# A change to a kernel

A Trainium2 kernel in Tile for eight cores. Each change is traced through the code before it is run; then its result is given, and at the end why.

## The inputs

From the reference program:

~~~python
D_MODEL = 2048
BATCH = 1
SEQ = 512
DEPTH = 1
CHUNK = 64
D_MIX = D_MODEL
D_REC = D_MIX // 2
REC_BLOCKS = 8
REC_BLOCK_W = D_REC // REC_BLOCKS
CONV_W = 4
LRU_C = 8.0
D_ATT = D_MIX - D_REC
HEAD_DIM = 128
N_HEADS = D_ATT // HEAD_DIM
Q_BLOCK = 128
D_FF = -(-8 * D_MODEL // (3 * 256)) * 256
D_IN = 2 * D_REC + 3 * D_ATT + N_HEADS
EPS = 1e-6
kernel_name = "hymba_rglru_fox_adaln_block"
_drawn_inputs = setup_float32
def setup_float32(seed: int = 0) -> dict:
    key = jax.random.key(0)
    ks = jax.random.split(key, 24)
    f32 = jnp.float32
    nrm = lambda k, shape, s: jax.random.normal(k, shape, f32) * s
    a0 = jax.random.uniform(ks[10], (DEPTH, D_REC), f32, 0.9, 0.999)
    return {
        'x': jax.random.normal(ks[0], (BATCH, SEQ, D_MODEL), f32),
        'c': jax.random.normal(ks[1], (BATCH, D_MODEL), f32),
        'w_ada': nrm(ks[2], (DEPTH, D_MODEL, 6 * D_MODEL), 0.5 * D_MODEL ** -0.5),
        'b_ada': nrm(ks[3], (DEPTH, 6 * D_MODEL), 0.02),
        'g_mix': 1.0 + nrm(ks[4], (DEPTH, D_MODEL), 0.02),
        'w_in': nrm(ks[5], (DEPTH, D_MODEL, D_IN), D_MODEL ** -0.5),
        'conv_w': nrm(ks[6], (DEPTH, CONV_W, D_REC), CONV_W ** -0.5),
        'conv_b': nrm(ks[7], (DEPTH, D_REC), 0.02),
        'w_gate_a': nrm(ks[8], (DEPTH, REC_BLOCKS, REC_BLOCK_W, REC_BLOCK_W), REC_BLOCK_W ** -0.5),
        'b_gate_a': nrm(ks[9], (DEPTH, D_REC), 0.02),
        'w_gate_x': nrm(ks[11], (DEPTH, REC_BLOCKS, REC_BLOCK_W, REC_BLOCK_W), REC_BLOCK_W ** -0.5),
        'b_gate_x': nrm(ks[12], (DEPTH, D_REC), 0.02),
        'lru_logit': jnp.log(a0) - jnp.log1p(-a0),
        'b_forget': 2.0 + nrm(ks[13], (DEPTH, N_HEADS), 0.5),
        'g_q': 1.0 + nrm(ks[14], (DEPTH, HEAD_DIM), 0.02),
        'g_k': 1.0 + nrm(ks[15], (DEPTH, HEAD_DIM), 0.02),
        'g_out_rec': 1.0 + nrm(ks[16], (DEPTH, D_REC), 0.02),
        'g_out_att': 1.0 + nrm(ks[17], (DEPTH, D_ATT), 0.02),
        'w_out': nrm(ks[18], (DEPTH, D_MIX, D_MODEL), D_MIX ** -0.5),
        'g_ffn': 1.0 + nrm(ks[19], (DEPTH, D_MODEL), 0.02),
        'w_up': nrm(ks[20], (DEPTH, D_MODEL, 2 * D_FF), D_MODEL ** -0.5),
        'w_down': nrm(ks[21], (DEPTH, D_FF, D_MODEL), D_FF ** -0.5),
    }
def setup_float32(seed=0):
    import zlib
    import numpy as np
    out = dict(_drawn_inputs(seed))
    spreads = {}
    factors = {'g_mix': 8.0,
     'conv_b': 5.128,
     'b_gate_a': 25.655,
     'b_gate_x': 24.035,
     'g_q': 8.0,
     'g_k': 8.0,
     'g_out_rec': 25.243,
     'g_out_att': 24.831,
     'g_ffn': 8.0}
    for name, (base, spread) in spreads.items():
        noise = np.random.default_rng([zlib.crc32(name.encode()), seed]).standard_normal(out[name].shape)
        drawn = base * np.exp(spread * noise) if base else spread * noise
        out[name] = __import__('jax').numpy.asarray(drawn.astype(out[name].dtype))
    for name, factor in factors.items():
        out[name] = (out[name] * factor).astype(out[name].dtype)
    return out
def setup_inputs():
    return {k: jnp.asarray(v).astype(jnp.bfloat16) for k, v in setup_float32(0).items()}
~~~

## The kernel

This version passes the check below. Parts that the changes do not touch are left out, as marked.

~~~python
import concourse.bass as bass
import concourse.tile as tile
from concourse import mybir
from concourse.masks import make_causal_mask, make_identity
BF = mybir.dt.bfloat16
F32 = mybir.dt.float32
AF = mybir.ActivationFunctionType
OP = mybir.AluOpType
AX = mybir.AxisListType
ALL8 = ("core_a", "core_b", "hbm")
GROUPS = [list(range(8))]
D = 2048
SEQ = 512
CH = 256
NCH = SEQ // CH
TPC = CH // 128
KT = D // 128
FFL = 704
NFT = 5
EPS = 1e-6
DEPTH = 4
def input_shard_spec():
# ... lines 23 to 28 stand in the diff
        "g_out_rec": (None, ALL8),
        "g_out_att": (None, ALL8),
        "g_ffn": (None, ALL8),
        "b_forget": (None, ALL8),
        "w_gate_a": (None, ALL8, None, None),
        "w_gate_x": (None, ALL8, None, None),
        "w_out": (None, None, ALL8),
        "w_down": (None, None, ALL8),
    }
def kernel(tc: tile.TileContext, ins: dict, outs: list) -> None:
    nc = tc.nc
    out = outs[0]
    V, S, PE, G = nc.vector, nc.scalar, nc.tensor, nc.gpsimd
    def gather(dst, src, pat, sizes=None):
        with tc.collective(replica_groups=GROUPS, shared_outs=[dst], sems=1) as cc:
            (recv,) = cc.sems
            inc = cc.remote_dma_broadcast_einops(dst, src, remote_sem=recv, repeat=pat, sizes=sizes)
            cc.wait_inc(recv, inc, acquire=[dst])
    chain = []
    def sync_on(i, on, why):
        tc.add_manual_dep(i.ins, on.ins.name,
                          mybir.DependencyInfo(mybir.DependencyClass.Sync, mybir.DependencyReason.DATA), reason=why)
    def load(dst, src, after=None):
        i = nc.sync.dma_start(out=dst, in_=src)
        if len(chain) >= DEPTH:
            sync_on(i, chain[-DEPTH], "bound the loads in flight")
        if after is not None:
            sync_on(i, after, "keep the queue short for an exchange")
        chain.append(i)
        return i
    def load4(dst, src, after=None):
        for h in range(4):
            load(dst[:, 4 * h:4 * h + 4, :], src[:, 4 * h:4 * h + 4, :], after)
    ET = mybir.EngineType
    S.preload_act_table_set("natural_log_exp_and_others")
    with tc.manual_schedule(engines={ET.PE, ET.Pool, ET.SP}), \
         tc.sbuf_pool(name="big", bufs=1) as big, \
         tc.sbuf_pool(name="cst", bufs=1) as cst, \
         tc.sbuf_pool(name="wk", bufs=1) as wk, \
         tc.psum_pool(name="ps", bufs=1) as ps:
        pid = nc.sync.partition_id()
        pid_g = nc.gpsimd.partition_id()
        ident = cst.tile([128, 128], BF, name="ident")
        make_identity(nc, ident[:])
        identf = cst.tile([128, 128], F32, name="identf")
        V.tensor_copy(out=identf[:], in_=ident[:])
        mask = cst.tile([128, 128], BF, name="mask")
        make_causal_mask(nc, mask[:], mask_val=-1e30)
        onesb = cst.tile([128, 128], BF, name="onesb")
        V.memset(onesb[:], 1.0)
        onesf = cst.tile([128, 128], F32, name="onesf")
        V.memset(onesf[:], 1.0)
        epsb = cst.tile([128, 1], F32, name="epsb")
        V.memset(epsb[:], EPS)
        oneb = cst.tile([128, 1], F32, name="oneb")
# ... lines 84 to 123 stand in the diff
        G.dma_start(out=bf_b[:], in_=ins["b_forget"][0:1, 0:1].to_broadcast([128, 1]))
        wga = cst.tile([128, 128], BF, name="wga")
        wgx = cst.tile([128, 128], BF, name="wgx")
        G.dma_start(out=wga[:], in_=ins["w_gate_a"][0, 0])
        G.dma_start(out=wgx[:], in_=ins["w_gate_x"][0, 0])
        wa2 = [big.tile([128, 16, 2, 256], BF, name="wa2a", tag="ova"), big.tile([128, 16, 2, 256], BF, name="wa2b", tag="ovb")]
# ... lines 130 to 145 stand in the diff
            for r in range(8):
                base = r * FFL
                load(wdn[:, r * 5:r * 5 + 5, :], ins["w_down"][0, base:base + 640].rearrange("(i p) n -> p i n", p=128))
            for r in range(8):
                base = r * FFL
                load(wdn[16 * r:16 * r + 16, 40:44, :], ins["w_down"][0, base + 640:base + 704].rearrange("(a p) n -> p a n", p=16))
            return wdn
        def rstd_from(dst, ss, n, w):
            t = wk.tile([128, w], F32, name="rst_t", bufs=2)
            S.activation(out=t[:], in_=ss, func=AF.Ln, bias=epsb[:], scale=1.0 / n)
            S.activation(out=dst, in_=t[:], func=AF.Exp, scale=-0.5)
        ce = cst.tile([128, 16], F32, name="ce")
        V.tensor_scalar(out=ce[:], in0=c_s[:], scalar1=-40.0, scalar2=None, op0=OP.max)
        S.activation(out=ce[:], in_=ce[:], func=AF.Exp, scale=-1.0)
        V.tensor_scalar(out=ce[:], in0=ce[:], scalar1=1.0, scalar2=None, op0=OP.add)
        V.reciprocal(out=ce[:], in_=ce[:])
        V.tensor_tensor(out=ce[:], in0=ce[:], in1=c_s[:], op=OP.mult)
# ... lines 163 to 187 stand in the diff
        rb = [cst.tile([128, CH], F32, name=f"rb{c}") for c in range(NCH)]
        def bc_x(c):
            pb = ps.tile([128, CH], F32, name="prb", tag="mm", bufs=5)
            for j in range(TPC):
                dg = wk.tile([128, 128], F32, name="dg", bufs=2)
# ... lines 193 to 228 stand in the diff
        cw = lambda i: col2[:, i:i + 1]
        CONVB, BGA, BGX, LRU, GREC, GATT, GQ, GK, GFF, BADA = 4, 5, 6, 7, 8, 9, 10, 11, 12, 14
        sp = cst.tile([128, 4], F32, name="sp")
        S.activation(out=sp[:, 0:1], in_=cw(LRU), func=AF.Abs)
        S.activation(out=sp[:, 1:2], in_=sp[:, 0:1], func=AF.Exp, scale=-1.0)
        S.activation(out=sp[:, 2:3], in_=sp[:, 1:2], func=AF.Ln, bias=oneb[:])
        V.tensor_scalar(out=sp[:, 3:4], in0=cw(LRU), scalar1=-1.0, scalar2=0.0, op0=OP.mult, op1=OP.max)
        V.tensor_tensor(out=sp[:, 3:4], in0=sp[:, 3:4], in1=sp[:, 2:3], op=OP.add)
        nsp = cst.tile([128, 2], F32, name="nsp")
        V.tensor_scalar(out=nsp[:, 0:1], in0=sp[:, 3:4], scalar1=-8.0, scalar2=None, op0=OP.mult)
        V.tensor_scalar(out=nsp[:, 1:2], in0=sp[:, 3:4], scalar1=-16.0, scalar2=None, op0=OP.mult)
        gqs = cst.tile([128, 1], F32, name="gqs")
        V.tensor_scalar(out=gqs[:], in0=cw(GQ), scalar1=cw(GK), scalar2=128 ** -0.5, op0=OP.mult, op1=OP.mult)
        bfc = cst.tile([128, 1], F32, name="bfc")
        V.tensor_copy(out=bfc[:], in_=bf_b[:])
        cws = cst.tile([128, 1], F32, name="cws")
        V.tensor_reduce(out=cws[:], in_=col2[:, 0:4], axis=AX.X, op=OP.add)
        qn = cst.tile([128, SEQ], F32, name="qn")
        kn = cst.tile([128, SEQ], F32, name="kn")
        vs = cst.tile([128, 4, 128], BF, name="vs")
        ncum = cst.tile([1, SEQ], F32, name="ncum")
        xrb = cst.tile([128, 3 + SEQ], F32, name="xrb")
        hrec = cst.tile([128, SEQ], F32, name="hrec")
        yS = [cst.tile([128, CH + 4], F32, name=f"yS{c}") for c in range(NCH)]
# ... lines 253 to 259 stand in the diff
            V.tensor_tensor(out=q0[:], in0=p[:], in1=rb[c][:], op=OP.mult)
            return q0
        bias = cst.tile([128, 8], F32, name="bias")
        BQ, BK, BV, BX, BY, BVG, CBX, FB = range(8)
        def shift_bias(off, col):
            pb = ps.tile([128, 2], F32, name="pbias", tag="sm", bufs=1)
            for k in range(KT):
                PE.matmul(pb[:], win[:, k, off:off + 128], sh1b[:, k, :], start=(k == 0), stop=(k == KT - 1))
            V.tensor_reduce(out=bias[:, col:col + 1], in_=pb[:], axis=AX.X, op=OP.add)
        bc = lambda i: bias[:, i:i + 1]
        def norm_a(q0, b):
            sq = wk.tile([128, CH], BF, name="sq", tag="b1", bufs=4)
            S.activation(out=sq[:], in_=q0[:], func=AF.Square, bias=b)
            return sq
        def norm_b(c, q0, sq, b, g, dst):
            sl = slice(c * CH, c * CH + CH)
            pb = ps.tile([128, CH], F32, name="pb", tag="mm", bufs=5)
            PE.matmul(pb[:], onesb[:], sq[:], start=True, stop=True)
            ln = wk.tile([128, CH], F32, name="lnq", tag="f1", bufs=9)
            S.activation(out=ln[:], in_=pb[:], func=AF.Ln, bias=epsb[:], scale=1.0 / 128)
            S.activation(out=ln[:], in_=ln[:], func=AF.Exp, scale=-0.5)
            V.scalar_tensor_tensor(out=dst[:, sl], in0=q0[:], scalar=b, in1=ln[:], op0=OP.add, op1=OP.mult)
            if g is not None:
# ... lines 283 to 296 stand in the diff
            PE.matmul(pb[:], onesf[:], fs[:], start=True, stop=True)
            V.tensor_tensor(out=bc(FB), in0=pb[:], in1=bfc[:], op=OP.add)
        def forget(c):
            sl = slice(c * CH, c * CH + CH)
            z = zt[c]
            za = wk.tile([128, TPC], F32, name="za", bufs=2)
            S.activation(out=za[:], in_=z[:], func=AF.Abs)
            S.activation(out=za[:], in_=za[:], func=AF.Exp, scale=-1.0)
            S.activation(out=za[:], in_=za[:], func=AF.Ln, bias=oneb[:])
            lf = wk.tile([128, TPC], F32, name="lf", bufs=2)
            V.scalar_tensor_tensor(out=lf[:], in0=z[:], scalar=0.0, in1=za[:], op0=OP.min, op1=OP.subtract)
            return lf
        def forget_b(c, lf):
            sl = slice(c * CH, c * CH + CH)
            pr = ps.tile([1, CH], F32, name="pr", tag="sm", bufs=1)
            for j in range(TPC):
                PE.transpose(pr[0:1, j * 128:j * 128 + 128], lf[:, j:j + 1], identf[:])
            V.tensor_tensor_scan(out=ncum[0:1, sl], data0=onesf[0:1, 0:1].to_broadcast([1, CH]), data1=pr[:],
                                 initial=(0.0 if c == 0 else ncum[0:1, c * CH - 1:c * CH]), op0=OP.mult, op1=OP.subtract)
# ... lines 316 to 325 left out
        def put_ss(c, j, sq):
            pq = ps.tile([128, TPC], F32, name="pq", tag="sm", bufs=1)
            for t in range(TPC):
                PE.matmul(pq[:, t:t + 1], sq[:, t * 128:t * 128 + 128], onesb[:, 0:1], start=True, stop=True)
            ssv = yS[c][:, CH:CH + 4]
            V.tensor_copy(out=ssv[:, j * TPC:(j + 1) * TPC], in_=pq[:])
        def scores(c):
            res = []
            for j in range(TPC):
                qt = c * TPC + j
                kl = (qt + 1) * 128
                sc = ps.tile([128, SEQ], F32, name="sc", tag="mm", bufs=5)
                PE.matmul(sc[:, 0:kl], qn[:, qt * 128:qt * 128 + 128], kn[:, 0:kl], start=True, stop=False)
                PE.matmul(sc[:, 0:kl], onesf[0:1, :], ncum[0:1, 0:kl], start=False, stop=False)
                PE.matmul(sc[:, kl - 128:kl], ident[:], mask[:], start=False, stop=True)
                mx = wk.tile([128, 1], F32, name="mx", bufs=2)
                V.tensor_reduce(out=mx[:], in_=sc[:, 0:kl], axis=AX.X, op=OP.max, negate=True)
                pr = wk.tile([128, SEQ], BF, name="prob", bufs=2)
                sm = wk.tile([128, 1], F32, name="sm_", bufs=2)
                S.activation(out=pr[:, 0:kl], in_=sc[:, 0:kl], func=AF.Exp, bias=mx[:], accum_out=sm[:])
                res.append((kl, pr, sm))
            return res
        def values(c, res):
            pts = []
            for j, (kl, pr, sm) in enumerate(res):
                V.reciprocal(out=sm[:], in_=sm[:])
                V.tensor_scalar(out=pr[:, 0:kl], in0=pr[:, 0:kl], scalar1=sm[:], scalar2=None, op0=OP.mult)
                n = kl // 128
                tp = ps.tile([128, 4, 128], BF, name="tpp", tag="tp", bufs=2)
                for kt in range(n):
                    PE.transpose(tp[:, kt, :], pr[:, kt * 128:kt * 128 + 128], ident[:])
                pT = wk.tile([128, 4, 128], BF, name="pT", bufs=2)
                V.tensor_copy(out=pT[:, 0:n, :], in_=tp[:, 0:n, :])
                pts.append((n, pT))
            return pts
        def values_b(c, pts):
            py = ps.tile([128, CH], F32, name="py", tag="mm", bufs=5)
            for j, (n, pT) in enumerate(pts):
                for kt in range(n):
                    PE.matmul(py[:, j * 128:j * 128 + 128], vs[:, kt, :], pT[:, kt, :], start=(kt == 0), stop=(kt == n - 1))
            return put_y(c, 1, py[:], cw(GATT), bc(BV), bc(BVG))
# ... lines 367 to 373 stand in the diff
            u = wk.tile([128, CH], F32, name="u", tag="u", bufs=1)
            S.activation(out=u[:], in_=xrb[:, 3 + o:3 + o + CH], func=AF.Identity, scale=cw(3), bias=bc(CBX))
            for k in range(3):
                V.scalar_tensor_tensor(out=u[:], in0=xrb[:, o + k:o + k + CH], scalar=cw(k), in1=u[:], op0=OP.mult, op1=OP.add)
            ub = wk.tile([128, CH], BF, name="ub", tag="b1", bufs=4)
            S.copy(out=ub[:], in_=u[:])
            return u, ub
        def rec_gates(c, ub):
            pg = ps.tile([128, 2, CH], F32, name="pg", tag="mm", bufs=5)
            PE.matmul(pg[:, 0, :], wga[:], ub[:], start=True, stop=True)
            PE.matmul(pg[:, 1, :], wgx[:], ub[:], start=True, stop=True)
            e = wk.tile([128, 2, CH], F32, name="e", bufs=1)
            for i in range(2):
                V.tensor_scalar(out=e[:, i, :], in0=pg[:, i, :], scalar1=cw(BGA + i), scalar2=-40.0, op0=OP.add, op1=OP.max)
            S.activation(out=e[:], in_=e[:], func=AF.Exp, scale=-1.0)
            S.activation(out=e[:], in_=e[:], func=AF.Ln, bias=oneb[:])
            return e
        def rec_gates_b(e):
            r = wk.tile([128, CH], F32, name="r", tag="f1", bufs=9)
            S.activation(out=r[:], in_=e[:, 0, :], func=AF.Exp, scale=-1.0)
            m = wk.tile([128, CH], F32, name="m", tag="f1", bufs=9)
# ... lines 395 to 402 left out
        def rec_gelu_a(c):
            pyr = proj(c, YO)
            if c == 0:
                shift_bias(YO, BY)
            y1 = unscale(c, pyr, "y1")
            V.tensor_scalar(out=y1[:], in0=y1[:], scalar1=bc(BY), scalar2=None, op0=OP.add)
            return y1
        def rec_gelu_b(y1):
            y2 = wk.tile([128, CH], F32, name="y2", tag="f1", bufs=9)
            S.activation(out=y2[:], in_=y1[:], func=AF.Square)
            V.tensor_scalar(out=y2[:], in0=y2[:], scalar1=0.044715 * 1.5957691216057308, scalar2=1.5957691216057308, op0=OP.mult, op1=OP.add)
            V.tensor_tensor(out=y2[:], in0=y2[:], in1=y1[:], op=OP.mult)
            V.tensor_scalar(out=y2[:], in0=y2[:], scalar1=-40.0, scalar2=None, op0=OP.max)
            return y2
        def rec_gelu_c(y1, y2):
            S.activation(out=y2[:], in_=y2[:], func=AF.Exp, scale=-1.0)
            S.activation(out=y2[:], in_=y2[:], func=AF.Ln, bias=oneb[:])
            S.activation(out=y2[:], in_=y2[:], func=AF.Exp, scale=-1.0)
            V.tensor_tensor(out=y2[:], in0=y2[:], in1=y1[:], op=OP.mult)
            return y2
        def rec_scan(c, u, a, m):
            o = c * CH
            sl = slice(o, o + CH)
            V.tensor_tensor(out=u[:], in0=u[:], in1=m[:], op=OP.mult)
            V.tensor_tensor_scan(out=hrec[:, sl], data0=a[:], data1=u[:], initial=(0.0 if c == 0 else hrec[:, o - 1:o]),
                                 op0=OP.mult, op1=OP.add)
        def rec_out(c, y2):
            V.tensor_tensor(out=y2[:], in0=y2[:], in1=hrec[:, c * CH:c * CH + CH], op=OP.mult)
            return put_y(c, 0, y2[:], cw(GREC))
# ... lines 432 to 434 left out
        def ada_vec(s):
            mp = ps.tile([128, 2, 2], F32, name="m2p", tag="sm", bufs=1)
            for j in range(2):
                for k in range(16):
                    PE.matmul(mp[:, j, :], wa2[s // 2][:, k, s % 2, j * 128:j * 128 + 128], cact[:, k, :],
                              start=(k == 0), stop=(k == 15))
            mv = m2[:, 2 * s:2 * s + 2]
            V.tensor_reduce(out=mv, in_=mp[:], axis=AX.X, op=OP.add)
            V.tensor_tensor(out=mv, in0=mv, in1=col2[:, BADA + 2 * s:BADA + 2 * s + 2], op=OP.add)
            if s == 2:
                V.scalar_tensor_tensor(out=s2[:], in0=mv, scalar=1.0, in1=col2[:, GFF:GFF + 2], op0=OP.add, op1=OP.mult)
        def ada_row(s):
            if True:
                pbc = ps.tile([128, 2, 128], F32, name="pbc", tag="mm", bufs=5)
                for j in range(2):
                    dg = wk.tile([128, 128], F32, name="dg", bufs=2)
# ... lines 451 to 457 stand in the diff
            return yr_
        def out_proj(c, yr_):
            ssr = wk.tile([128, 2 * TPC], F32, name="ssr", bufs=2)
            V.tensor_reduce(out=ssr[:], in_=yr_[:, :, CH:CH + 4].rearrange("p r c -> p c r"), axis=AX.X, op=OP.add)
            rs = wk.tile([128, 2 * TPC], F32, name="rsy", bufs=2)
            rstd_from(rs[:], ssr[:], 1024, 2 * TPC)
            ss2 = wk.tile([128, TPC], F32, name="ss2", bufs=2)
            first = []
            for t in range(TPC):
                tt = c * TPC + t
                po = ps.tile([128, 2, 256], F32, name="po", tag="mm", bufs=5)
                for j in range(2):
                    for r in range(8):
                        mi = PE.matmul(po[:, j, :], yr_[:, r, 0:CH].bitcast(BF)[:, j * CH + t * 128:j * CH + t * 128 + 128], wo[:, j * 8 + r, :],
                                       start=(r == 0), stop=(r == 7))
                        first.append(mi)
                w0 = wk.tile([128, 256], F32, name="w0", tag="f1", bufs=9)
                S.activation(out=w0[:], in_=po[:, 0, :], func=AF.Copy, scale=rs[:, t:t + 1])
                V.scalar_tensor_tensor(out=w0[:], in0=po[:, 1, :], scalar=rs[:, TPC + t:TPC + t + 1], in1=w0[:], op0=OP.mult, op1=OP.add)
                V.tensor_tensor(out=w0[:], in0=w0[:], in1=gtb[:, 0, :], op=OP.mult)
                V.tensor_tensor(out=x1[:, tt, :], in0=w0[:], in1=xs[:, tt, :], op=OP.add)
                jk = wk.tile([128, 256], BF, name="jk", tag="b1", bufs=4)
                S.activation(out=jk[:], in_=x1[:, tt, :], func=AF.Square, accum_out=ss2[:, t:t + 1])
            s2r = wk.tile([128, 8, TPC], F32, name="s2r", bufs=2)
            gather(s2r[:], ss2[:], "R p c -> S p R c")
            return s2r, first[0]
        def ffn_in(c, s2r):
            s2s = wk.tile([128, TPC], F32, name="s2s", bufs=2)
            V.tensor_reduce(out=s2s[:], in_=s2r[:].rearrange("p r c -> p c r"), axis=AX.X, op=OP.add)
            r2 = wk.tile([128, TPC], F32, name="r2", bufs=2)
            rstd_from(r2[:], s2s[:], D, TPC)
            xns = []
            for t in range(TPC):
                tt = c * TPC + t
                xn = wk.tile([128, 256], BF, name="xn2", bufs=2)
                V.tensor_scalar(out=xn[:], in0=x1[:, tt, :], scalar1=r2[:, t:t + 1], scalar2=None, op0=OP.mult)
# ... lines 494 to 499 stand in the diff
                    sent = PE.transpose(tp[:, j, t * 128:t * 128 + 128], xn[:, j * 128:j * 128 + 128], ident[:])
            for j in range(2):
                V.tensor_scalar(out=h2S[c][:, j, :], in0=tp[:, j, :], scalar1=s2[:, j:j + 1], scalar2=m2[:, 2 + j:3 + j],
                                op0=OP.mult, op1=OP.add)
            h2 = big.tile([128, 8, 2, CH], BF, name="h2R", tag="hT", bufs=2)
            gather(h2[:], h2S[c][:], "R p j c -> S p R j c")
            return h2, sent
        act = {}
        def up_proj(c, h2, table):
            aS = [wk.tile([128, 3, CH], BF, name="aSa"), wk.tile([128, 2, CH], BF, name="aSb")]
            aH = wk.tile([64, CH], BF, name="aH")
            aR = big.tile([128, NFT * 8 * CH], BF, name="aR", tag=("ova", "ovb")[c])
# ... lines 512 to 514 left out
            def mm(cols):
                p = ps.tile([128, CH], F32, name="pu", tag="mm", bufs=5)
                for k in range(KT):
                    PE.matmul(p[:], cols(k), h2[:, k // 2, k % 2, :], start=(k == 0), stop=(k == KT - 1))
# ... lines 519 to 543 left out
            V.tensor_tensor(out=aH[:], in0=sg[0:64, :], in1=ph[64:128, :], op=OP.mult)
            gather(aRv[1], aS[1][:], "R p i c -> S p R i c")
            gather(aRH[:], aH[:], "R (a p) c -> S (R p) a c", {"a": 4, "p": 16})
            yield
        def down_proj(c, aR, aRH):
            for t in range(TPC):
                tt = c * TPC + t
                pd = ps.tile([128, 256], F32, name="pd", tag="mm", bufs=5)
                sl = slice(t * 128, t * 128 + 128)
                n = 0
                for i in range(NFT):
                    for r in range(8):
                        PE.matmul(pd[:], aR[i // 3][:, r, i % 3, sl], wdn[:, r * 5 + i, :], start=(n == 0), stop=False)
                        n += 1
                for a in range(4):
                    PE.matmul(pd[:], aRH[:, a, sl], wdn[:, 40 + a, :], start=False, stop=(a == 3))
                o = wk.tile([128, 256], F32, name="o", tag="f1", bufs=9)
                V.tensor_tensor(out=o[:], in0=pd[:], in1=gtb[:, 1, :], op=OP.mult)
                ob = wk.tile([128, 256], BF, name="ob", tag="b1", bufs=4)
                V.tensor_tensor(out=ob[:], in0=o[:], in1=x1[:, tt, :], op=OP.add)
# ... lines 564 to 571 stand in the diff
            return q0, norm_a(q0, bc(BQ))
        def kproj(c):
            pk = proj(c, KO)
            if c == 0:
                shift_bias(KO, BK)
            k0 = unscale(c, pk)
            return k0, norm_a(k0, bc(BK))
        def qnorm(c, q):
            norm_b(c, *q, bc(BQ), gqs[:], qn)
        def knorm(c, k):
            norm_b(c, *k, bc(BK), None, kn)
        def row_scale(c):
# ... lines 584 to 646 stand in the diff
            next(up0)
            pts = values(1, res)
            a, m = rec_gates_b(e)
            y2 = rec_gelu_b(y1)
            next(up0)
            satt = values_b(1, pts)
# ... lines 653 to 670 stand in the diff
                pass
        for i, _ in enumerate(up_proj(1, h2b, True)):
            if i == 0:
                ada_vec(3)
            if i == 1:
                ada_row(3)
        down_proj(0, *act[0])
        down_proj(1, *act[1])
~~~

## The check

Each version is built for the chip and then run in the instruction-level simulator with its race detector on. The run must end, and the outputs must be finite and agree with the reference within bounds. A version can fail by a data race, a semaphore race, a deadlock, NaN or inf, wrong values, a read of memory that it has not written, or a refusal by the build. The simulator fills memory that was never written with NaN and refuses most reads of bytes that still belong to an earlier tile. Tile gives a tile its slot at its first write; tiles of one tag take their slots in the order in which the code first writes them, while other ready work may be reordered; a deadlock over slots is found when the kernel is built. The race detector takes semaphore waits and drains, with what follows from them, as order. Queue order serves between TensorE's matmuls and transposes, except in the row-tile case below; on another engine it does not order a compute instruction's write after an earlier compute instruction's read, whatever the distance. It also counts as data races, when nothing orders them, two engines on one PSUM bank and 32-partition quadrant, reads included; two matmuls from different row tiles of one tiling mode into one bank and quadrant; and two Pool instructions in which different Q7 cores both read or both write the same 16 partitions, the cores being counted from each operand's start partition. A wait on an engine's compute instruction covers its earlier compute instructions. Most reads of SBUF or PSUM bytes last written under another tensor's name are refused, padding included.

## Change 1, to the kernel above

~~~diff
--- before.py
+++ after.py
@@ -23,6 +23,7 @@
     return {
         "conv_w": (None, None, ALL8),
         "conv_b": (None, ALL8),
+        "g_mix": (None, ALL8),
         "b_gate_a": (None, ALL8),
         "b_gate_x": (None, ALL8),
         "lru_logit": (None, ALL8),
@@ -84,40 +85,31 @@
         V.memset(oneb[:], 1.0)
         c_s = cst.tile([128, 16], BF, name="c_s")
         S.dma_start(out=c_s[:], in_=ins["c"][0].rearrange("(p k) -> p k", k=16))
-        v1 = cst.tile([48, 128], BF, name="v1")
-        S.dma_start(out=v1[0:32, :], in_=ins["b_ada"][0, 0:4096].rearrange("(r c) -> r c", c=128))
-        S.dma_start(out=v1[32:48, :], in_=ins["g_mix"][0].rearrange("(r c) -> r c", c=128))
+        bada_v = ins["b_ada"][0].rearrange("(s r c) -> s r c", s=6, c=128)
+        v1 = cst.tile([6, 128], BF, name="v1")
+        G.dma_start(out=v1[0:2, :], in_=bada_v[1, bass.ds(pid_g * 2, 2), :])
+        G.dma_start(out=v1[2:4, :], in_=ins["g_mix"][0].rearrange("(r c) -> r c", c=128))
+        G.dma_start(out=v1[4:6, :], in_=bada_v[0, bass.ds(pid_g * 2, 2), :])
         v2 = cst.tile([22, 128], BF, name="v2")
         S.dma_start(out=v2[0:4, :], in_=ins["conv_w"][0])
         for i, nm in enumerate(["conv_b", "b_gate_a", "b_gate_x", "lru_logit", "g_out_rec", "g_out_att", "g_q", "g_k"]):
             S.dma_start(out=v2[4 + i:5 + i, :], in_=ins[nm][0:1, :])
-        xview = ins["x"][0].rearrange("(t p) d -> t p d", p=128)
-        xch = [big.tile([128, TPC, D], BF, name="xch", tag="xt", bufs=2) for _ in range(NCH)]
-        xt = [xch[t // TPC][:, t % TPC, :] for t in range(4)]
         wada = ins["w_ada"][0].rearrange("(p k) (s n) -> p k s n", k=16, s=6)
         xs = cst.tile([128, 4, 256], BF, name="xs")
         load(xs[:], ins["x"][0].rearrange("(t p) d -> p t d", p=128)[:, :, bass.ds(pid * 256, 256)])
         wa1 = big.tile([128, 16, 2, 256], BF, name="wa1", tag="ovb")
-        for s in range(2):
+        def load_wa1(s):
             load4(wa1[:, :, s, :], wada[:, :, s, bass.ds(pid * 256, 256)])
-        for t in range(TPC):
-            load(xt[t], xview[t])
+        load_wa1(1)
         win_v = ins["w_in"][0].rearrange("(k p) n -> p k n", p=128)
         win = big.tile([128, 16, 641], BF, name="win", tag="ovc")
         QO, KO, VO, FO, XO, YO = 0, 128, 256, 384, 385, 513
-        def load_win(off, base):
-            load4(win[:, :, off:off + 128], win_v[:, :, bass.ds(pid * 128 + base, 128)])
+        def load_win(off, base, after=None):
+            load4(win[:, :, off:off + 128], win_v[:, :, bass.ds(pid * 128 + base, 128)], after)
         with nc.allow_non_contiguous_dma(reason="one forget column"):
             load(win[:, :, FO:FO + 1], win_v[:, :, bass.ds(pid + 5120, 1)])
         load_win(XO, 0)
-        load_win(QO, 2048)
-        load_win(KO, 3072)
-        load_win(VO, 4096)
-        load_win(YO, 1024)
-        for t in range(TPC, 4):
-            load(xt[t], xview[t])
         G.dma_start(out=v2[12:14, :], in_=ins["g_ffn"][0].rearrange("(r c) -> r c", c=128))
-        bada_v = ins["b_ada"][0].rearrange("(s r c) -> s r c", s=6, c=128)
         for i in range(4):
             G.dma_start(out=v2[14 + 2 * i:16 + 2 * i, :], in_=bada_v[2 + i, bass.ds(pid_g * 2, 2), :])
         bf_b = cst.tile([128, 1], BF, name="bf_b")
@@ -130,16 +122,11 @@
         def load_wa2(s, after=None):
             load4(wa2[s // 2][:, :, s % 2, :], wada[:, :, 2 + s, bass.ds(pid * 256, 256)], after)
         wo = big.tile([128, 16, 256], BF, name="wo")
-        load_wa2(0)
-        load4(wo[:], ins["w_out"][0].rearrange("(k p) n -> p k n", p=128))
-        load_wa2(1)
-        load_wa2(2)
         wup = big.tile([128, 16, 2, FFL], BF, name="wup")
         wup_v = ins["w_up"][0].rearrange("(k p) (s n) -> p k s n", p=128, s=2)
         def load_up(lo, hi, after=None, halves=(0, 1)):
             for s in halves:
                 load4(wup[:, :, s, lo:hi], wup_v[:, :, s, bass.ds(pid * FFL + lo, hi - lo)], after)
-        load_up(0, 256)
         whf = cst.tile([128, 16, 128], BF, name="whf")
         def load_down():
             wdn = big.tile([128, 44, 256], BF, name="wdn", tag="ovc")
@@ -163,25 +150,54 @@
         cact = cst.tile([128, 16, 2], BF, name="cact")
         V.tensor_copy(out=cact[:, :, 0], in_=ce[:])
         V.tensor_tensor(out=cact[:, :, 1], in0=ce[:], in1=cact[:, :, 0], op=OP.subtract)
-        m1s = cst.tile([128, 8], F32, name="m1s")
+        hS = [cst.tile([128, CH + 4], F32, name=f"hS{c}", tag=f"hs{c}", bufs=1) for c in range(NCH)]
+        hT = [big.tile([128, 8, CH + 4], F32, name="hT", tag="hT", bufs=2) for _ in range(NCH)]
+        x1 = cst.tile([128, 4, 256], F32, name="x1")
         for t in range(4):
             jk = wk.tile([128, 256], BF, name="jk", tag="b1", bufs=4)
-            S.activation(out=jk[:], in_=xs[:, t, :], func=AF.Square, accum_out=m1s[:, 4 + t:5 + t])
-        m1p = ps.tile([128, 4, 2], F32, name="m1p", tag="sm", bufs=1)
-        for s in range(2):
+            S.activation(out=jk[:], in_=xs[:, t, :], func=AF.Square, accum_out=hS[0][:, CH + t:CH + t + 1])
+        pt = ps.tile([128, 128], BF, name="pt", tag="tp", bufs=2)
+        PE.transpose(pt[:, 0:6], v1[:], ident[0:6, 0:6])
+        col1 = cst.tile([128, 6], F32, name="col1")
+        V.tensor_copy(out=col1[:], in_=pt[:, 0:6])
+        xp = ps.tile([128, 2, 2, CH], BF, name="xp", tag="tp", bufs=2)
+        for c in range(NCH):
+            for j in range(2):
+                for t in range(TPC):
+                    PE.transpose(xp[:, c, j, t * 128:t * 128 + 128], xs[:, c * TPC + t, j * 128:j * 128 + 128], ident[:])
+        def gemv1(s):
+            mp = ps.tile([128, 2, 2], F32, name="m1p", tag="sm", bufs=1)
             for j in range(2):
                 for k in range(16):
-                    PE.matmul(m1p[:, 2 * s + j, :], wa1[:, k, s, j * 128:j * 128 + 128], cact[:, k, :],
-                              start=(k == 0), stop=(k == 15))
-        V.tensor_reduce(out=m1s[:, 0:4], in_=m1p[:], axis=AX.X, op=OP.add)
-        m1r = cst.tile([128, 8, 8], F32, name="m1r")
-        gather(m1r[:], m1s[:], "R p c -> S p R c")
-        pt = ps.tile([128, 128], BF, name="pt", tag="tp", bufs=2)
-        PE.transpose(pt[:, 0:48], v1[:], ident[0:48, 0:48])
-        col1 = cst.tile([128, 48], F32, name="col1")
-        V.tensor_copy(out=col1[:], in_=pt[:, 0:48])
-        hT = [big.tile([128, KT, CH], BF, name="hT", tag="hT", bufs=2) for _ in range(NCH)]
-        x1 = cst.tile([128, 4, 256], F32, name="x1")
+                    PE.matmul(mp[:, j, :], wa1[:, k, s, j * 128:j * 128 + 128], cact[:, k, :], start=(k == 0), stop=(k == 15))
+            mv = wk.tile([128, 2], F32, name="mv", bufs=2)
+            V.tensor_reduce(out=mv[:], in_=mp[:], axis=AX.X, op=OP.add)
+            return mv
+        mv = gemv1(1)
+        s1 = cst.tile([128, 2], F32, name="s1")
+        V.tensor_tensor(out=s1[:], in0=mv[:], in1=col1[:, 0:2], op=OP.add)
+        V.scalar_tensor_tensor(out=s1[:], in0=s1[:], scalar=1.0, in1=col1[:, 2:4], op0=OP.add, op1=OP.mult)
+        def send_h(c):
+            hv = hS[c][:, 0:CH].bitcast(BF)
+            S.activation(out=hv[:, 0:CH], in_=xp[:, c, 0, :], func=AF.Copy, scale=s1[:, 0:1])
+            return V.tensor_scalar(out=hv[:, CH:2 * CH], in0=xp[:, c, 1, :], scalar1=s1[:, 1:2], scalar2=None, op0=OP.mult)
+        with tc.high_priority():
+            sent = send_h(0)
+            gather(hT[0][:], hS[0][:], "R p c -> S p R c")
+        load_win(QO, 2048, sent)
+        load_wa1(0)
+        load_win(KO, 3072)
+        load_win(YO, 1024)
+        load_win(VO, 4096)
+        last_w = chain[-2]
+        load_wa2(0)
+        load4(wo[:], ins["w_out"][0].rearrange("(k p) n -> p k n", p=128))
+        load_wa2(1)
+        load_wa2(2)
+        load_up(0, 256)
+        def hk(c, k, lo=0, hi=CH):
+            o = (k % 2) * CH
+            return hT[c][:, k // 2, 0:CH].bitcast(BF)[:, o + lo:o + hi]
         ssx = cst.tile([128, 4], F32, name="ssx")
         rsx4 = cst.tile([128, 4], F32, name="rsx4")
         rsx = [rsx4[:, c * TPC:c * TPC + TPC] for c in range(NCH)]
@@ -193,36 +209,7 @@
                 V.tensor_scalar(out=dg[:], in0=identf[:], scalar1=rsx[c][:, j:j + 1], scalar2=None, op0=OP.mult)
                 PE.matmul(pb[:, j * 128:j * 128 + 128], onesf[:], dg[:], start=True, stop=True)
             return pb
-        def tr_x(c, kq, tag="tp"):
-            tp = ps.tile([128, 4, CH], BF, name="tpx", tag=tag, bufs={"tp": 2, "mm": 5}[tag])
-            for j in range(TPC):
-                for k in range(4):
-                    PE.transpose(tp[:, k, j * 128:j * 128 + 128],
-                                 xt[c * TPC + j][:, (kq * 4 + k) * 128:(kq * 4 + k + 1) * 128], ident[:])
-            return tp
-        def mod_x(c, kq, tp):
-            for i in range(4):
-                k = kq * 4 + i
-                if i == 3 or (i == 1 and kq % 2):
-                    S.activation(out=hT[c][:, k, :], in_=tp[:, i, :], func=AF.Copy, scale=s1[:, k:k + 1])
-                else:
-                    V.tensor_scalar(out=hT[c][:, k, :], in0=tp[:, i, :], scalar1=s1[:, k:k + 1], scalar2=None, op0=OP.mult)
-        tpx = [tr_x(0, kq, ("tp", "mm")[kq // 2]) for kq in range(4)]
-        sh1 = cst.tile([128, 16], F32, name="sh1")
-        s1 = cst.tile([128, 16], F32, name="s1")
-        V.tensor_tensor(out=s1[:].rearrange("p (r j) -> p r j", j=2), in0=m1r[:, :, 2:4],
-                        in1=col1[:, 16:32].rearrange("p (r j) -> p r j", j=2), op=OP.add)
-        V.scalar_tensor_tensor(out=s1[:], in0=s1[:], scalar=1.0, in1=col1[:, 32:48], op0=OP.add, op1=OP.mult)
-        V.tensor_reduce(out=ssx[:], in_=m1r[:, :, 4:8].rearrange("p r c -> p c r"), axis=AX.X, op=OP.add)
-        rstd_from(rsx4[:], ssx[:], D, 4)
-        for kq in range(4):
-            mod_x(0, kq, tpx[kq])
-        V.tensor_tensor(out=sh1[:].rearrange("p (r j) -> p r j", j=2), in0=m1r[:, :, 0:2],
-                        in1=col1[:, 0:16].rearrange("p (r j) -> p r j", j=2), op=OP.add)
-        sh1b = cst.tile([128, 16, 2], BF, name="sh1b")
-        V.tensor_copy(out=sh1b[:, :, 0], in_=sh1[:])
-        V.tensor_tensor(out=sh1b[:, :, 1], in0=sh1[:], in1=sh1b[:, :, 0], op=OP.subtract)
-        pt = ps.tile([128, 128], BF, name="pt", tag="tp", bufs=2)
+        pt = ps.tile([128, 128], BF, name="pt", tag="sm", bufs=1)
         PE.transpose(pt[:, 0:22], v2[:], ident[0:22, 0:22])
         col2 = cst.tile([128, 22], F32, name="col2")
         V.tensor_copy(out=col2[:], in_=pt[:, 0:22])
@@ -253,7 +240,7 @@
         def proj(c, off):
             p = ps.tile([128, CH], F32, name="pp", tag="mm", bufs=5)
             for k in range(KT):
-                PE.matmul(p[:], win[:, k, off:off + 128], hT[c][:, k, :], start=(k == 0), stop=(k == KT - 1))
+                PE.matmul(p[:], win[:, k, off:off + 128], hk(c, k), start=(k == 0), stop=(k == KT - 1))
             return p
         def unscale(c, p, name="q0"):
             q0 = wk.tile([128, CH], F32, name=name, tag="f1", bufs=9)
@@ -283,14 +270,20 @@
                 V.tensor_scalar(out=dst[:, sl], in0=dst[:, sl], scalar1=g, scalar2=None, op0=OP.mult)
         zt = [cst.tile([128, TPC], F32, name=f"zt{c}") for c in range(NCH)]
         def vproj(c, j):
-            p = ps.tile([128, 129], F32, name="pv", tag="mm", bufs=5)
+            p = ps.tile([128, 128], F32, name="pv", tag="mm", bufs=5)
             for k in range(KT):
-                PE.matmul(p[:], hT[c][:, k, j * 128:j * 128 + 128], win[:, k, VO:VO + 129], start=(k == 0), stop=(k == KT - 1))
-            V.tensor_scalar(out=zt[c][:, j:j + 1], in0=p[:, 128:129], scalar1=rsx[c][:, j:j + 1], scalar2=bc(FB), op0=OP.mult, op1=OP.add)
-            S.activation(out=vs[:, c * TPC + j, :], in_=p[:, 0:128], func=AF.Copy, scale=rsx[c][:, j:j + 1])
+                PE.matmul(p[:], hk(c, k, j * 128, j * 128 + 128), win[:, k, VO:VO + 128], start=(k == 0), stop=(k == KT - 1))
+            S.activation(out=vs[:, c * TPC + j, :], in_=p[:], func=AF.Copy, scale=rsx[c][:, j:j + 1])
+        def fproj(c):
+            p = ps.tile([128, TPC], F32, name="pf", tag="sm", bufs=1)
+            for j in range(TPC):
+                for k in range(KT):
+                    PE.matmul(p[:, j:j + 1], hk(c, k, j * 128, j * 128 + 128), win[:, k, FO:FO + 1], start=(k == 0), stop=(k == KT - 1))
+            V.tensor_tensor(out=zt[c][:], in0=p[:], in1=rsx[c], op=OP.mult)
+            V.tensor_scalar(out=zt[c][:], in0=zt[c][:], scalar1=bc(FB), scalar2=None, op0=OP.add)
         def shift_forget():
             fj = wk.tile([128, 16], F32, name="fj", bufs=1)
-            V.tensor_tensor(out=fj[:], in0=win[:, :, FO], in1=sh1[:], op=OP.mult)
+            V.tensor_tensor(out=fj[:], in0=win[:, :, FO], in1=sh1, op=OP.mult)
             fs = wk.tile([128, 1], F32, name="fs", bufs=1)
             V.tensor_reduce(out=fs[:], in_=fj[:], axis=AX.X, op=OP.add)
             pb = ps.tile([128, 1], F32, name="pbf", tag="sm", bufs=1)
@@ -367,7 +360,6 @@
         def rec_conv(c, px):
             o = c * CH
             if c == 0:
-                shift_bias(XO, BX)
                 V.tensor_scalar(out=xrb[:, 0:3], in0=bc(BX).to_broadcast([128, 3]), scalar1=-1.0, scalar2=None, op0=OP.mult)
                 V.scalar_tensor_tensor(out=bc(CBX), in0=bc(BX), scalar=cws[:], in1=cw(CONVB), op0=OP.mult, op1=OP.add)
             V.tensor_tensor(out=xrb[:, 3 + o:3 + o + CH], in0=px[:], in1=rb[c][:], op=OP.mult)
@@ -451,7 +443,7 @@
                     V.tensor_scalar(out=dg[:], in0=identf[:], scalar1=m2[:, 2 * s + j:2 * s + j + 1], scalar2=None, op0=OP.mult)
                     PE.matmul(pbc[:, j, :], onesf[:], dg[:], start=True, stop=True)
                 V.tensor_copy(out=gtb[:, s // 3, :], in_=pbc[:].rearrange("p a b -> p (a b)"))
-        h2S = [cst.tile([128, 2, CH], BF, name=f"h2S{c}") for c in range(NCH)]
+        h2S = {}
         def gather_y(c):
             yr_ = big.tile([128, 8, CH + 4], F32, name="yR", tag="xt", bufs=2)
             gather(yr_[:], yS[c][:], "R p c -> S p R c")
@@ -494,6 +486,7 @@
                 xns.append(xn)
             return xns
         def ffn_send(c, xns):
+            h2S[c] = cst.tile([128, 2, CH], BF, name=f"h2S{c}", tag=f"hs{c}", bufs=1)
             tp = ps.tile([128, 2, CH], BF, name="tph", tag="tp", bufs=2)
             for t, xn in enumerate(xns):
                 for j in range(2):
@@ -564,8 +557,8 @@
                 oR = big.tile([128, 8, 256], BF, name="oR", tag="xt", bufs=2)
                 gather(oR[:], ob[:], "R p c -> S p R c")
                 nc.sync.dma_start(out=out[0, tt * 128:tt * 128 + 128, :].rearrange("p (r c) -> p r c", c=256), in_=oR[:])
-        def qproj(c):
-            pq = proj(c, QO)
+        def qproj(c, pq=None):
+            pq = proj(c, QO) if pq is None else pq
             if c == 0:
                 shift_bias(QO, BQ)
             q0 = unscale(c, pq)
@@ -584,63 +577,74 @@
             prb = bc_x(c)
             S.copy(out=rb[c][:], in_=prb[:])
         px = proj(0, XO)
+        V.tensor_reduce(out=ssx[:], in_=hT[0][:, :, CH:CH + 4].rearrange("p r c -> p c r"), axis=AX.X, op=OP.add)
+        rstd_from(rsx4[:], ssx[:], D, 4)
         row_scale(0)
+        row_scale(1)
+        pq = proj(0, QO)
+        mv = gemv1(0)
+        sh1o = cst.tile([128, 2], F32, name="sh1o")
+        V.tensor_tensor(out=sh1o[:], in0=mv[:], in1=col1[:, 4:6], op=OP.add)
+        sh1 = cst.tile([128, 8, 2], F32, name="sh1")
+        gather(sh1[:], sh1o[:], "R p c -> S p R c")
+        sh1 = sh1[:].rearrange("p r j -> p (r j)")
+        sh1b = cst.tile([128, 16, 2], BF, name="sh1b")
+        V.tensor_copy(out=sh1b[:, :, 0], in_=sh1)
+        V.tensor_tensor(out=sh1b[:, :, 1], in0=sh1, in1=sh1b[:, :, 0], op=OP.subtract)
+        shift_bias(XO, BX)
         u, ub = rec_conv(0, px)
-        q = qproj(0)
-        row_scale(1)
+        q = qproj(0, pq)
+        shift_forget()
         k = kproj(0)
         e = rec_gates(0, ub)
         qnorm(0, q)
-        shift_forget()
-        vproj(0, 0)
+        fproj(0)
         knorm(0, k)
         a, m = rec_gates_b(e)
+        forget_b(0, forget(0))
+        y1 = rec_gelu_a(0)
+        res = scores(0)
+        y2 = rec_gelu_b(y1)
+        pts = values(0, res)
+        rec_gelu_c(y1, y2)
+        rec_scan(0, u, a, m)
+        srec = rec_out(0, y2)
+        vproj(0, 0)
         vproj(0, 1)
         shift_bias(VO, BV)
         V.tensor_tensor(out=bc(BVG), in0=bc(BV), in1=cw(GATT), op=OP.mult)
-        y1 = rec_gelu_a(0)
-        forget_b(0, forget(0))
-        tpx = [tr_x(1, kq) for kq in range(2)]
-        res = scores(0)
-        y2 = rec_gelu_b(y1)
-        rec_gelu_c(y1, y2)
-        for kq in range(2):
-            mod_x(1, kq, tpx[kq])
-        tpx = [tr_x(1, kq, "mm") for kq in range(2, 4)]
+        put_ss(0, 0, srec)
         with tc.high_priority():
-            pts = values(0, res)
             satt = values_b(0, pts)
             put_ss(0, 1, satt)
-            rec_scan(0, u, a, m)
-            srec = rec_out(0, y2)
-            put_ss(0, 0, srec)
-            yr0 = gather_y(0)
+        sync_on(send_h(1), last_w, "keep the queue for the weights")
+        gather(hT[1][:], hS[1][:], "R p c -> S p R c")
+        yr0 = gather_y(0)
         with tc.manual_schedule(engines={ET.DVE, ET.Activation}):
-            for kq in range(2, 4):
-                mod_x(1, kq, tpx[kq - 2])
+            px = proj(1, XO)
+            u, ub = rec_conv(1, px)
+            q = qproj(1)
+            k = kproj(1)
             ada_vec(0)
-            px = proj(1, XO)
+            qnorm(1, q)
+            fproj(1)
             ada_row(0)
-            u, ub = rec_conv(1, px)
             s2r, got = out_proj(0, yr0)
             load_up(256, 512, got, (0,))
-            q = qproj(1)
-            k = kproj(1)
+            knorm(1, k)
+            lf = forget(1)
+            vproj(1, 0)
+            vproj(1, 1)
             ada_vec(1)
             ada_vec(2)
             xns = ffn_in(0, s2r)
-            qnorm(1, q)
-            vproj(1, 0)
-            vproj(1, 1)
-            h2a, sent = ffn_send(0, xns)
+            forget_b(1, lf)
+            y1 = rec_gelu_a(1)
+            h2a, sent =            h2a, sent = ffn_send(0, xns)
             load_up(256, 512, sent, (1,))
             load_up(512, 704)
             load_wa2(3)
             wdn = load_down()
-            knorm(1, k)
-            lf = forget(1)
-            y1 = rec_gelu_a(1)
-            forget_b(1, lf)
             e = rec_gates(1, ub)
             res = scores(1)
             up0 = up_proj(0, h2a, False)
@@ -653,18 +657,19 @@
             rec_scan(1, u, a, m)
             rec_gelu_c(y1, y2)
             srec = rec_out(1, y2)
+            next(up0)
+            next(up0)
             next(up0)
             put_ss(1, 0, srec)
             put_ss(1, 1, satt)
             yr1 = gather_y(1)
             for s in range(2):
                 G.tensor_copy(out=whf[:, :, 64 * s:64 * s + 64], in_=wup[:, :, s, 640:704])
-            for _ in range(3):
-                next(up0)
+            next(up0)
+            next(up0)
             s2r, _ = out_proj(1, yr1)
             next(up0)
             xns = ffn_in(1, s2r)
-            next(up0)
             next(up0)
             h2b, _ = ffn_send(1, xns)
             for _ in up0:
~~~

### Trace

1. The hunks in order.
 - Spec: `g_mix` becomes sharded eight ways, so `ins["g_mix"][0]` has 256 values.
 - Loads: `v1` shrinks to [6,128] and is written by three Pool DMAs. The full-width `xch` tiles (tag "xt") go, `load_wa1(s)` is split, and several loads move later.
 - Prologue: new `hS[c]` [128,260] F32 (tags hs0, hs1), `hT[c]` as [128,8,260] F32 (tag "hT"), `xp` (tag "tp"), `gemv1`, `s1` [128,2], `send_h`, `hk`. The gather of `m1r` goes.
 - `tr_x`, `mod_x` and the old `sh1`, `s1`, `sh1b` go. The `pt` tile for `v2` moves to tag "sm".
 - `proj` and `vproj` read `hk`; the forget column moves to `fproj` (tag "sm").
 - `shift_bias(XO, BX)` leaves `rec_conv`. `h2S[c]` is allocated in `ffn_send` under tags hs0 and hs1.
 - `qproj` takes an optional `pq`. The main sequence is reordered, with gathers of `sh1` and `hT[1]` added, and the `next(up0)` calls move.

2. `v1`: rows 0:2 hold `bada_v[1]` (scale), rows 2:4 `g_mix`, rows 4:6 `bada_v[0]` (shift). `b_ada` has 12288 values, viewed as 6 x 16 x 128, so `ds(pid_g * 2, 2)` takes this core's 256. After the transpose, `col1[:, 0:2]`, `2:4` and `4:6` match their uses in `s1` and `sh1o`. All six rows are written before `PE.transpose(pt[:, 0:6], v1[:], ident[0:6, 0:6])`.

3. Index mapping. `send_h` puts j=0 at bf16 columns 0:256 and j=1 at 256:512 of `hS[c][:, 0:CH].bitcast(BF)`. `hk(c, k)` reads rank k // 2 at `o = (k % 2) * CH`: k=0 is rank 0 column 0, k=7 is rank 3 column 256, k=15 is rank 7 column 256. The feature is (k // 2) * 256 + (k % 2) * 128, which agrees with `"(k p) n -> p k n"` of `win`. `sh1` as `"p r j -> p (r j)"` has the same order. The mapping closes.

4. Who writes the 260 columns that each gather sends? For c=0: `accum_out=hS[0][:, CH + t:CH + t + 1]` runs with t = 0..3 and writes columns 256..259; `send_h(0)` writes 0..255. So `gather(hT[0][:], hS[0][:], ...)` reads only written bytes. `ssx` sums columns 256:260 of `hT[0]` over eight ranks for all four token tiles, which serves both halves of `rsx4`.

5. For c=1: `gather(hT[1][:], hS[1][:], "R p c -> S p R c")` names the whole tile, 260 columns. The writers of `hS[1]` are the two instructions of `send_h(1)`: `hv[:, 0:CH]` on ScalarE and `hv[:, CH:2 * CH]` on VectorE. Since `hv` is `hS[c][:, 0:CH].bitcast(BF)`, these cover 512 bf16 values, 1024 bytes, F32 columns 0..255. The statistics loop indexes `hS[0]` for every t, never `hS[1]`.
 Is there a memset or another writer of `hS[1][:, 256:260]`? None is printed, and `hS` is a name this change introduces, so the parts left out as untouched cannot write it. `h2S[1]` uses tag hs1 only later and under its own name.
 So 16 bytes per partition, on every core, are read by the remote broadcast with no write before them. This holds on every schedule.

6. Does a later reader matter? `hT[1]` is read through `hk`, which stops at column 255, and `ssx` reads `hT[0]` only. The unwritten values would not reach the output. The check, however, lists a read of memory not written as a failure in itself, and the broadcast makes that read as its source operand.

7. PSUM. `xp` is 2 x 2 x 256 bf16 = 2048 bytes, one bank. `send_h` reads it from ScalarE and VectorE, the same bank and quadrants. Is that a collision? Both reads are of one tile, and Tile serializes two engines on a bank within a tensor. The Trainium skill's PSUM page counts read against read as a collision, so that ordering is needed, and Tile supplies it. The tags still sum to 5 + 2 + 1 = 8 banks.

8. "tp" slots. `pt` and `xp` take both. The first `tpp` of `values(0)` can follow `pt`, and the second can follow the first once that is copied to `pT`; the slot of `xp` is held until `send_h(1)`, later in the code. Can this hang? `send_h(1)` needs `s1`, `xp` and `last_w`. `last_w` is `chain[-2]` right after `load_win(VO, 4096)`, a load that needs no later TensorE work. VectorE and ScalarE are not manually ordered there, so `send_h(1)` can run ahead. No cycle appears.

9. SP order. `load_wa2(2)` writes `wa2b` in slot "ovb" after `wa1` is freed by `gemv1(0)`. That waits for `load_wa1(0)`, `proj(0, XO)` and `proj(0, QO)`, whose loads all precede it on SP, and for the first gather, which is also earlier. `load_win(QO, 2048, sent)` waits on VectorE, whose `send_h(0)` needs `load_wa1(1)`, earlier too. No cycle.

10. "hT" has two slots. `h2R` for chunk 0 follows the last read of `hT[0]`, in `vproj(0, 1)`, which precedes `ffn_send(0, xns)`. `h2R` for chunk 1 follows `rec_gelu_a(1)`. `h2S[c]` follows the gather that read `hS[c]`. `load_down` on "ovc" now comes after the last `win` read. These close.

11. Accumulation. `fproj` opens two groups in one bank, but column j=0 has stopped before `start` for j=1 clears the bits. The Trainium skill's PSUM page says `first_mm` clears bits and not data, so column 0 keeps its sum.

12. Order of the small values. `shift_bias(XO, BX)` precedes `rec_conv(0, px)`. `shift_forget()` precedes `fproj(0)`, and `forget_b(0, ...)` precedes `scores(0)`. `BVG` and both `vproj(0, ...)` precede `values_b(0, pts)`. `sh1` and `sh1b` are bound before the closures that use them are called.

13. `h2a, sent =            h2a, sent = ffn_send(0, xns)` is a legal chained assignment of one call's result. The calls of `next(up0)` were 2 + 1 + 3 + 3 = 9 and are now 2 + 3 + 2 + 2 = 9. Five instead of three now precede the write of `whf`. The lines that read `whf` are left out, so that point stays open; at least nine steps exist, and the 64-row tail stands at the end of the generator.

14. Space. "hT" grows by 2 x 128 bytes and `hS` adds 16 bytes, before padding, to each slot. `m1r` (256), `m1s` (32) and most of `col1` (168) go. The growth is negligible.

15. Weighing. The indices, the slots and the order of the other moved reads hold. The one certain fault is step 5: the whole-tile gather of `hS[1]` takes in columns 256..259, which only `hS[0]` receives. The forecast is a refused read of never-written memory at the second exchange. The remaining doubt is whether the simulator objects to a remote copy whose stray values no later instruction uses.

Verdict before the run: it reads memory that it has not written, or goes out of bounds (chance of passing: 17 in 100).

### Result

The version read memory that it had not written, or went out of bounds.

~~~text
concourse.bass_interp.WorkerFailure: Worker process crashed during simulation: 5 (exit code 1)
Worker 5 raised RuntimeError: Attempt to read data for sbuf tensor hS1_188 (id: 30) accessed memory that's partially uninitialized
~~~

## Why change 1 failed

Another version passed the same check. Against the failing version:

~~~diff
--- before.py
+++ after.py
@@ -152,6 +152,7 @@
         V.tensor_tensor(out=cact[:, :, 1], in0=ce[:], in1=cact[:, :, 0], op=OP.subtract)
         hS = [cst.tile([128, CH + 4], F32, name=f"hS{c}", tag=f"hs{c}", bufs=1) for c in range(NCH)]
         hT = [big.tile([128, 8, CH + 4], F32, name="hT", tag="hT", bufs=2) for _ in range(NCH)]
+        V.memset(hS[1][:, CH:CH + 4], 0.0)
         x1 = cst.tile([128, 4, 256], F32, name="x1")
         for t in range(4):
             jk = wk.tile([128, 256], BF, name="jk", tag="b1", bufs=4)
~~~

`gather(hT[1][:], hS[1][:], "R p c -> S p R c")` sends all 260 F32 columns of `hS[1]`. Its only writers are the two instructions of `send_h(1)`, and they write through `hS[c][:, 0:CH].bitcast(BF)`: 512 bf16 values, which are F32 columns 0 to 255. The square sums of all four token tiles go to `hS[0][:, CH + t:CH + t + 1]`, so columns 256 to 259 of `hS[1]`, 16 bytes per partition, have no writer under that name. The broadcast's source read meets them on every schedule, and worker 5 stops with "Attempt to read data for sbuf tensor hS1_188" and "partially uninitialized". The rule, that most reads of unwritten bytes are refused, this broadcast's source read among them, comes from the check's text and the message.

The repair's `V.memset(hS[1][:, CH:CH + 4], 0.0)` writes exactly those columns. It makes the payload defined, a full cure of the reported read.

The printed readers of `hT[1]` go through `hk`, which stops at column 255, while `ssx` takes its four columns from `hT[0]`. On a chip the stray 16 bytes would be copied and not used, so by the code only the checker objects (not run).

`yS[c]` also has width `CH + 4` and is gathered whole; there `put_ss(c, 0, ...)` and `put_ss(c, 1, ...)` fill the four extra columns.

The trace in hindsight. The forecast was right. Step 5 decided it, by counting 512 bf16 values as columns 0 to 255 against a 260-column source.

Step 14 holds in its numbers, taken before padding. A slot was `[128, KT, CH]` BF, 16 x 256 x 2 = 8192 bytes; it becomes 8 x 260 x 4 = 8320, so two slots grow by 256 bytes. Its list of savings leaves out `s1`, which shrinks from 64 bytes to 8, while `sh1` keeps its 64; the conclusion stands.

The doubt of step 15, whether a copy with unused stray values is refused, is settled by the message. Its "second exchange" holds only for the `hT` exchanges: `gather(sh1[:], sh1o[:], ...)` stands between them, so the refused gather is the third in code order. Step 13 left the `whf` readers open on left-out lines; the passing repaired version, with the same order, gave no fault there.

To carry over. When a tile is packed with a payload and a few extra columns and then sent whole, count the written columns for each instance separately; here only the first instance received the extras.
